# A change to a kernel

A Trainium2 kernel in raw Bass. Each change is traced through the code before it is run; then its result is given, and at the end why.

## The inputs

From the reference program:

~~~python
D_MODEL = 2048
BATCH = 1
SEQ = 256
DEPTH = 1
DEC_BATCH = 8
DEC_SEQ = 4
PAST_LEN = 2048
PAGE_SIZE = 128
LRU_WIDTH = D_MODEL // 2
POOL_WIDTH = D_MODEL - LRU_WIDTH
MIX_WIDTH = LRU_WIDTH + POOL_WIDTH
LRU_HEADS = 8
LRU_HEAD_DIM = LRU_WIDTH // LRU_HEADS
CONV_WIDTH = 4
LRU_C = 8.0
POOL_WINDOWS = (2, 4, 8, 16)
POOL_GROUPS = len(POOL_WINDOWS)
POOL_GROUP_DIM = POOL_WIDTH // POOL_GROUPS
POOL_HIST = max(POOL_WINDOWS) - 1
PEER_HEADS = 8
PEER_NKEYS = 128
PEER_EXPERTS = PEER_NKEYS * PEER_NKEYS
PEER_TOPK = 16
PEER_DKEY = 256
PEER_DHALF = PEER_DKEY // 2
PEER_BLOCK = 128
N_MOD = 6
EPS = 1e-6
kernel_name = 'hymba_rglru_pool_peer_adaln_step'
~~~

The reference program's inputs, by name, type and shape:

~~~text
x_prompt: float32 [1, 256, 2048]
x_sample: float32 [8, 4, 2048]
c_prompt: float32 [1, 2048]
c_sample: float32 [8, 2048]
state_conv: float32 [1, 8, 3, 1024]
state_lru: float32 [1, 8, 1024]
state_pool: float32 [1, 8, 15, 1024]
w_ada: float32 [1, 2048, 12288]
b_ada: float32 [1, 12288]
norm1_g: float32 [1, 2048]
w_in: float32 [1, 2048, 3072]
conv_w: float32 [1, 4, 1024]
conv_b: float32 [1, 1024]
lru_wa: float32 [1, 8, 128, 128]
lru_ba: float32 [1, 8, 128]
lru_wx: float32 [1, 8, 128, 128]
lru_bx: float32 [1, 8, 128]
lru_lambda: float32 [1, 1024]
pool_w: float32 [1, 4, 256, 256]
pool_b: float32 [1, 4, 256]
pool_scale: float32 [1, 1024]
gnorm_lru_g: float32 [1, 1024]
gnorm_pool_g: float32 [1, 1024]
w_out: float32 [1, 2048, 2048]
norm2_g: float32 [1, 2048]
peer_wq: float32 [1, 2048, 2048]
peer_keys: float32 [1, 8, 2, 128, 128]
peer_u: float32 [1, 16384, 2048]
peer_v: float32 [1, 16384, 2048]
final_g: float32 [2048]
~~~

## The kernel

This version passes the check below. Parts that the changes do not touch are left out, as marked.

~~~python
import numpy as np
import concourse.bass as bass
from concourse import mybir
from contextlib import ExitStack, contextmanager
F = mybir.dt.float32
FR = mybir.dt.float32r
I32 = mybir.dt.int32
U32 = mybir.dt.uint32
ALU = mybir.AluOpType
ACT = mybir.ActivationFunctionType
AX = mybir.AxisListType
P = 128
D = 2048
DC = D // P
SEQ = 256
NB, NS = 8, 4
T = SEQ + NB * NS
NC = 1 + NB
LC = 8
CW = 4
# ... lines 21 to 24 left out
CS = CW - 1 + NS
CAT = CW - 1 + SEQ
CL = CAT + NB * CS
XL = CL - (CW - 1)
PS = HIST + NS
PAT = HIST + SEQ
PL = PAT + NB * PS
PAIRS = [(a, TOPK // (a + 1)) for a in range(8)]
NCAND = sum(n for _, n in PAIRS) + 8
TT = 3
TP = TT * P
# ... lines 36 to 46 stand in the diff
M0 = A5 + DC
ZP = NZ + 2 * DC
EG = 8
NG = P // EG
NU = M0 + 2 * P
NPOOL = 2 * EG
TCH = 16
NCH = T // TCH
_z = [ORDER.index(("z", n)) for n in range(NZ)]
# ... lines 56 to 62 stand in the diff
    return M0 + 2 * EG + 2 * EG * g if g < NG - 1 else NU - EG
def lows(u):
    return u + 1 - (NPOOL if u >= M0 else 0)
VCOLS = [("b_ada", 96), ("norm1", DC), ("norm2", DC), ("final", DC), ("gn_lru", LC), ("gn_pool", LC),
# ... lines 67 to 69 left out
for _n, _w in VCOLS:
# ... lines 71 to 73 left out
NHIST = LC * NB * (CW - 1) + LC * NB * HIST
class Chain:
    def __init__(self, eng, sem):
        self.eng, self.sem, self.n, self.base = eng, sem, 0, None
    def done(self, ins):
        ins.then_inc(self.sem, 1)
        self.n += 1
    def wait(self):
        self.eng.wait_ge(self.sem, self.n if self.base is None else self.base + (self.n - self.start))
    def link(self, ins):
        self.done(ins)
        self.wait()
# ... lines 86 to 95 left out
def at_least(eng, sem, value):
    if not isinstance(value, int) or value > 0:
        eng.wait_ge(sem, value)
# ... lines 99 to 102 left out
def hybrid_step(nc, w_stream, vecs_d, c_d, hist_d, x_d, lruw_d, poolw_d, keys_d,
                o_y, o_conv, o_lru, o_pool):
    ctx = ExitStack()
    with ctx:
        def sb(name, shape, dt=F, scope=None):
            return (scope or ctx).enter_context(nc.sbuf_tensor(name, shape, dt))
        def sem(name):
            return ctx.enter_context(nc.semaphore(name))
        raw = sb("raw", [P, RAW, 2048])
        w_hi = sb("w_hi", [P, SPL, 2048], FR)
        w_lo = sb("w_lo", [P, SPL, 2048], FR)
        act_hi = sb("act_hi", [P, DC, T], FR)
        act_lo = sb("act_lo", [P, DC, T], FR)
        x = sb("x", [P, DC, T])
        vecs = sb("vecs", [P, NV])
        mod = sb("mod", [P, 6, DC, NC])
        scale1 = sb("scale1", [P, DC, NC])
        scale2 = sb("scale2", [P, DC, NC])
# ... lines 121 to 124 left out
        rstd = sb("rstd", [P, 2, T])
        soft = sb("soft", [P, 6, LC])
# ... lines 127 to 137 left out
        gw_lo = sb("gw_lo", [P, 2, EG, T], FR)
# ... lines 139 to 144 left out
        def bank(b, n=512, at=0):
            return ps[:, b * 512 + at:b * 512 + at + n]
        def vec(name):
            o, w = VOFF[name]
            return vecs[:, o:o + w]
# ... lines 150 to 165 left out
        gate, hist = view(gate_o, LC, T), view(gate_o, NHIST)
        xc_f, sB = view(xc_o, LC, CL), view(xc_o, 6, PL)
        ra_f, dd = view(ra_o, LC, CL), view(ra_o, LC, T)
        ii_f, sA = view(ii_o, LC, CL), view(ii_o, LC, PL)
        xc, ra, ii = xc_f[:, :, 0:XL], ra_f[:, :, 0:XL], ii_f[:, :, 0:XL]
        poolw = view(wts_o, 4, 2, 2 * P)
        lruw = view(wts_o, 2, LC, P)
        tanhs = ucat[:, :, 0:XL]
        y_pool, y_lru = view(pcat_o, LC, T), view(ucat_o, LC, T)
        ysq = view(ra_o, 2 * LC, T)
        work1 = view(xc_o, DC, T)
        work2 = view(pcat_o, DC, T)
# ... lines 178 to 205 left out
        one1 = view(carve(4 * 8 * P), 4, 8, P)
        one2 = view(carve(4 * 8 * P), 4, 8, P)
        assert at[0] <= idT_end - 3 * T
# ... lines 209 to 214 stand in the diff
        consts = sem("consts")
        csil_ready, chi_ready, clo_ready = sem("csil_ready"), sem("chi_ready"), sem("clo_ready")
        sq_ready, stat_ready, std_ready, rstd_ready = sem("sq_ready"), sem("stat_ready"), sem("std_ready"), sem("rstd_ready")
        row_ready = sem("row_ready")
        lo_pool = sem("lo_pool")
        modT_done, mod_ready = sem("modT_done"), sem("mod_ready")
        bank_free = [sem("bank0_free"), sem("bank1_free")]
        t_ready, ahi_ready, alo_ready = sem("t_ready"), sem("ahi_ready"), sem("alo_ready")
        hist_ready = sem("hist_ready")
        gate_ready = sem("gate_ready")
        states_saved, pool_saved = sem("states_saved"), sem("pool_saved")
        d_ready, pool_mm, ypool_ready = sem("d_ready"), sem("pool_mm"), sem("ypool_ready")
        conv_ready, lru_mm, sig_ready, loga_ready = sem("conv_ready"), sem("lru_mm"), sem("sig_ready"), sem("loga_ready")
        tanh_ready, a_ready, var_ready, mult_ready = sem("tanh_ready"), sem("a_ready"), sem("var_ready"), sem("mult_ready")
        soft_a, soft_b, soft_c = sem("soft_a"), sem("soft_b"), sem("soft_c")
        scan_ready, hl_saved = sem("scan_ready"), sem("hl_saved")
# ... lines 231 to 245 left out
        def by_seq(t, start, step):
            return t[:, :, start:start + NB * step].rearrange("p c (b k) -> p c b k", k=step)
        def wait_evacuated(eng, n):
            eng.wait_ge(bank_free[0], n // 2)
            eng.wait_ge(bank_free[1], n // 2)
        block = ctx.enter_context(nc.Block())
        @block.sync
        def _(sp):
            for u in range(RAW):
                sp.dma_start(raw[:, u, :], w_stream[u]).then_inc(raw_in[u], 16)
            for u in range(RAW, M0 + NPOOL + RAW):
                if u - RAW < M0:
                    sp.wait_ge(lo_ready, lows(u - RAW))
                else:
                    sp.wait_ge(lo_pool, u - RAW - M0 + 1)
                sp.dma_start(raw[:, u % RAW, :], w_stream[u]).then_inc(raw_in[u % RAW], 16)
            u0 = M0 + NPOOL
            with sp.Fori(0, (NU - u0) // RAW - 1) as i:
                for k in range(RAW):
                    sp.wait_ge(lo_ready, i * RAW + lows(u0 + k))
                    sp.dma_start(raw[:, k, :], w_stream[i * RAW + (u0 + RAW + k)]).then_inc(raw_in[k], 16)
            sp.wait_ge(states_saved, 2)
# ... lines 268 to 275 left out
        def _(pool):
            ch = Chain(pool, pool_steps)
            nc.gpsimd.memset(csplit[:, :].bitcast(F), 0.0).then_inc(consts, 1)
# ... lines 279 to 281 left out
                           allow_small_or_imprecise_dtypes=True).then_inc(consts, 1)
            ch.link(nc.gpsimd.memset(ident[:, :], 0.0))
# ... lines 284 to 290 stand in the diff
                nc.gpsimd.tensor_copy(ucat[:, c, CAT:CL].rearrange("p (b k) -> p b k", k=CS)[:, :, 0:CW - 1],
                                      hist_conv[:, c]).then_inc(hist_ready, 1)
# ... lines 293 to 297 left out
            nc.gpsimd.tensor_copy(o_cv[:, :, 0, :], ucat[:, :, SEQ:SEQ + CW - 1]).then_inc(states_saved, 1)
            nc.gpsimd.tensor_copy(o_cv[:, :, 1:, :], by_seq(ucat, CAT, CS)[:, :, :, NS:]).then_inc(states_saved, 1)
            pool.wait_ge(scan_ready, LC)
            nc.gpsimd.tensor_copy(o_hl[:, :, 0], xc[:, :, SEQ - 1]).then_inc(hl_saved, 1)
            nc.gpsimd.tensor_copy(o_hl[:, :, 1:], by_seq(xc_f, CAT, CS)[:, :, :, NS - 1]).then_inc(hl_saved, 1)
            def pair_indices(i):
# ... lines 304 to 306 left out
                for a, n in PAIRS:
                    o = sum(m for b, m in PAIRS if b < a)
                    nc.gpsimd.tensor_tensor(cidx[0:r, :, o:o + n], topf[0:r, :, 0, a:a + 1].to_broadcast([r, HEADS, n]),
                                            topf[0:r, :, 1, 0:n], ALU.add).then_inc(cidx_ready, 1)
                nc.gpsimd.tensor_tensor(cidx[0:r, :, NCAND - 8:], topf[0:r, :, 0, 8:TOPK],
                                        topf[0:r, :, 1, 0:1].to_broadcast([r, HEADS, 8]), ALU.add).then_inc(cidx_ready, 1)
            def lo_group(g):
# ... lines 314 to 319 stand in the diff
            lo_group(0)
            pair_indices(1)
            lo_group(1)
            pair_indices(2)
            def times_gates(i):
                for h in range(4):
                    pool.wait_ge(pairs_ready, i * 4 + (h + 1))
                    g = idT[:, 2, bass.ds(i * 32 + 8 * h, 8)].unsqueeze(2).to_broadcast([P, 8, P])
                    nc.gpsimd.tensor_tensor(one2[:, h], one2[:, h], g, ALU.mult).then_inc(onehots_ready, 1)
# ... lines 329 to 331 left out
        def _(act):
            ch = Chain(act, act_steps)
            act.dma_start(c_ap := view(gate_o + NHIST, DC, NC), c_d).then_inc(in_c, 16)
            act.dma_start(vecs[:, :], vecs_d).then_inc(in_vecs, 16)
# ... lines 336 to 354 stand in the diff
                nc.scalar.activation(out, bank(bank_no, T), ACT.Sqrt, bias=epsc[:, :], scale=1.0 / width).then_inc(std_ready, 1)
            hi(0)
# ... lines 357 to 361 left out
            nc.scalar.activation(cpart[:, :, 0:NC], csil, ACT.Copy).then_inc(chi_ready, 1)
            def rows(part, base, bs):
# ... lines 364 to 380 stand in the diff
            nc.scalar.activation(soft[:, 2, :], soft[:, 1, :], ACT.Ln, bias=1.0).then_inc(soft_a, 1)
            def lru_weights():
                act.wait_ge(pool_mm, LC)
                act.dma_start(lruw, lruw_d).then_inc(in_lruw, 16)
            def lru_gate(c):
# ... lines 386 to 401 stand in the diff
                for back, bs in ((0, (0, 1)), (1, (2, 3))):
                    k = ORDER[u - back]
                    if k[0] == "ada" and k[2] == DC - 1 and u - back >= 2 * DC and u < O0 - 1:
                        act.wait_ge(pe_unit, u - back + 1)
                        rows(k[1], 4, bs)
                for f in extra.get(u, []):
# ... lines 408 to 431 stand in the diff
            wait_evacuated(act, NZ + DC)
# ... lines 433 to 441 stand in the diff
                    hi_next(Q0, i, 4, k)
            def score_rows(i):
# ... lines 444 to 450 left out
            def exps(i):
                r = P if i < TT - 1 else T - (TT - 1) * P
                act.wait_ge(dif_ready, i + 1)
                nc.scalar.activation(best[0:r], best[0:r], ACT.Exp).then_inc(exp_ready, 1)
            def early_tiles(g):
                for k in range(EG):
                    u = u_unit(g) + k
                    hi(u + 1)
                    act.wait_ge(pe_unit, u + 1)
                    nc.scalar.activation(gelq[:, g * EG + k, :], bank(k % 2, T), ACT.Gelu_apprx_tanh).then_inc(bank_free[k % 2], 1)
# ... lines 461 to 463 left out
            act.wait_ge(pe_unit, A5 + DC)
# ... lines 465 to 472 left out
            def gate_chunks(i):
                for c in range(2):
                    at_least(act, stage_out[c], i * 16)
                    for h in range(2):
                        for q in range(2):
                            act.wait_ge(gmm[2 * c + h][q], i + 1)
                            t0 = 8 * h + 4 * q
                            nc.scalar.activation(stage[:, c, :, t0:t0 + 4].rearrange("p n t -> p t n"),
                                                 bank(4 + 2 * h + q).rearrange("p (t n) -> p t n", n=P),
                                                 ACT.Copy).then_inc(gcopied, 1)
# ... lines 483 to 485 left out
            def load_gates(g, par):
                act.dma_start(gates_in[:, par], gates_dram.rearrange("c p (g k) t -> g p c (k t)", k=EG)[g]
                              ).then_inc(gate_in[par], 16)
# ... lines 489 to 491 left out
            def expert_tiles(hi_of, u, tile, par):
                for k in range(EG):
                    hi_of(k)
                    act.wait_ge(pe_unit, u(k) + 1)
                    nc.scalar.activation(gel[:, k % 2, :], bank(k % 2, T), ACT.Gelu_apprx_tanh).then_inc(bank_free[k % 2], 1)
                    act.wait_ge(prod_done, tile(k) + 1)
                    nc.scalar.activation(gw_hi[:, par, k, :], prod[:, k % 2, :], ACT.Copy).then_inc(gwhi_ready, 1)
            load_gates(1, 1)
            for t in range(2 * EG):
                act.wait_ge(prod_done, t + 1)
                nc.scalar.activation(gw_hi[:, t // EG, t % EG, :], prod[:, t % 2, :], ACT.Copy).then_inc(gwhi_ready, 1)
# ... lines 503 to 512 left out
            nc.scalar.activation(acc[:, :, :], x[:, :, :], ACT.Square).then_inc(sq_ready, 1)
            stats(5, rstd[:, 0, :], D, 6)
        @block.vector
        def _(dve):
            ch = Chain(dve, dve_steps)
            link = ch.link
            V = nc.vector
# ... lines 520 to 539 stand in the diff
            lo(0)
            dve.wait_ge(chi_ready, 1)
            csil = view(gate_o + NHIST + DC * NC, DC, NC)
            V.tensor_tensor(cpart[:, :, NC:], csil, cpart[:, :, 0:NC].bitcast(F), ALU.subtract).then_inc(clo_ready, 1)
            dve.wait_ge(in_vecs, 16)
            bias = vec("b_ada").rearrange("p (m c) -> p m c", m=6)
            def mod_part(m, base):
                dve.wait_ge(modT_done, 4 * m + 4)
                mt = bank(base, DC * 2 * NC).rearrange("p (c n) -> p c n", n=2 * NC)
                link(V.tensor_tensor(mod[:, m, :, :], mt[:, :, 0:NC], bias[:, m, :].unsqueeze(2).to_broadcast([P, DC, NC]), ALU.add))
                V.tensor_tensor(mod[:, m, :, :], mod[:, m, :, :], mt[:, :, NC:2 * NC], ALU.add).then_inc(mod_ready, 1)
                if m in (1, 4):
                    dve.wait_ge(mod_ready, m + 1)
                    s, g = (scale1, "norm1") if m == 1 else (scale2, "norm2")
                    link(V.tensor_scalar(s[:, :, :], mod[:, m, :, :], 1.0, None, ALU.add))
# ... lines 555 to 568 stand in the diff
                win = WINDOWS[g]
                p = pcat[:, 2 * g:2 * g + 2, :]
                d = dd[:, 2 * g:2 * g + 2, :]
                s = s[:, c0:c0 + 2, :]
# ... lines 573 to 585 left out
                ch.wait()
# ... lines 587 to 621 left out
            def pool_out(c):
                dve.wait_ge(pool_saved, 16)
                dve.wait_ge(pool_mm, c + 1)
                V.tensor_scalar(y_pool[:, c, :], bank(2 + c % 2, T), vec("pool_b")[:, c:c + 1], vec("pool_s")[:, c:c + 1],
                                ALU.add, ALU.mult).then_inc(ypool_ready, 1)
# ... lines 627 to 630 left out
            extra = {}
            def at_unit(u, *fs):
                extra[u] = extra.get(u, []) + list(fs)
# ... lines 634 to 637 left out
            at_unit(z8 + 8, sums16)
            at_unit(z8 + 9, softplus8)
            for c in range(LC):
# ... lines 641 to 653 stand in the diff
                k = ORDER[u - 3]
                if k[0] == "ada" and k[2] == DC - 1 and u - 3 >= 2 * DC:
                    mod_part(k[1], 4)
# ... lines 657 to 689 stand in the diff
                                       in1=x[:, c, 0:SEQ], op0=ALU.mult, op1=ALU.add)
                tmp = rstd[:, 1, 0:NB * NS].rearrange("p (b t) -> p b t", t=NS)
                link(V.tensor_tensor(tmp, src[:, SEQ:T].rearrange("p (b t) -> p b t", t=NS),
                                     mod[:, m, c, 1:].unsqueeze(2).to_broadcast([P, NB, NS]), ALU.mult))
                V.tensor_tensor(xs, xs, tmp, ALU.add).then_inc(ready, 1)
            with ch.loop(0, DC // 4, 4) as i:
                for k in range(4):
                    lo_next(O0, i, 4, k)
                    dve.wait_ge(pe_unit, i * 4 + (O0 + k + 1))
                    dve.wait_ge(bank_free[1 - k % 2], i * 2 + (NZ + k + 1) // 2)
# ... lines 700 to 710 stand in the diff
                    dve.wait_ge(pe_unit, i * 4 + (Q0 + k + 1))
                    V.tensor_copy(qT[:, i * 4 + k, 0:T], bank(k % 2, T)).then_inc(bank_free[k % 2], 1)
# ... lines 713 to 719 left out
            def route(i, between):
# ... lines 721 to 727 left out
                ch.wait()
                V.tensor_scalar(topf[0:r, :, 0, :], topi[0:r, :, 0, :].bitcast(U32), float(P), None, ALU.mult).then_inc(lists_ready, 1)
# ... lines 730 to 738 left out
                ch.wait()
# ... lines 740 to 814 left out
            def add_up(lo_of, unit, units, uses):
                for b in range(4):
                    dve.wait_ge(vbank_free[b], uses + 1)
                for k in range(EG):
                    lo_of(k)
                    dve.wait_ge(vhalf_done, units + (k + 1))
                    for h in range(2):
                        c = 2 * k + h
                        if h == 1:
                            dve.wait_ge(pe_unit, unit + (k + 1))
                        V.tensor_tensor(acc[:, c, :], acc[:, c, :], bank(2 + c % 4, T), ALU.add).then_inc(vbank_free[c % 4], 1)
# ... lines 826 to 844 left out
            V.tensor_tensor(xs, xs, accs, ALU.add).then_inc(x2_ready, 1)
# ... lines 846 to 848 left out
            for c in range(DC):
                n = V.scalar_tensor_tensor(out=acc[:, c, :], in0=x[:, c, :], scalar=vec("final")[:, c:c + 1],
                                           in1=rstd[:, 0, :], op0=ALU.mult, op1=ALU.mult)
            n.then_inc(out_ready, 1)
# ... lines 853 to 869 stand in the diff
                pe.wait_ge(sq_ready, n)
                for c in range(chunks):
                    i = mm(bank(b, T), ones[:, :], src[:, c, :], start=c == 0, stop=c == chunks - 1)
                i.then_inc(stat_ready, 1)
# ... lines 874 to 887 stand in the diff
                    pe.wait_ge(row_ready, 4 * m + b + 1)
                    for c in range(4):
                        n = nc.tensor.transpose(bank(base, 2 * NC, (4 * b + c) * 2 * NC),
                                                modrow[0:2 * NC, b % 2, c * P:(c + 1) * P], ident[0:2 * NC, 0:2 * NC])
# ... lines 892 to 907 stand in the diff
                pe.wait_ge(d_ready, g + 1)
                if c >= 2:
                    pe.wait_ge(ypool_ready, c - 1)
# ... lines 911 to 913 left out
            def lru_mm_of(c):
                pe.wait_ge(in_lruw, 16)
                pe.wait_ge(ypool_ready, LC)
                pe.wait_ge(conv_ready, c + 1)
                if c >= 1:
                    pe.wait_ge(sig_ready, c)
# ... lines 920 to 937 stand in the diff
                        turn_rows(k[1], 4, bs)
# ... lines 939 to 951 stand in the diff
                r = P if t < TT - 1 else T - (TT - 1) * P
                at_least(pe, score_copied, t)
# ... lines 954 to 956 left out
            def transposes(t):
# ... lines 958 to 960 left out
                for j in range(3):
                    n = nc.tensor.transpose(bank(2 + t % 2, r, j * r), sel[0:r, j, :], ident[0:r, 0:r])
                n.then_inc(selT_done, 1)
# ... lines 964 to 972 stand in the diff
            for k in range(DC):
                ada_unit(A5 + k, 5, k, 0)
            turn_rows(5, 0, range(4))
            scores(1)
            pe.wait_ge(mod_ready, 6)
# ... lines 978 to 980 left out
            def dense_gates(i):
                for h in range(4):
                    pe.wait_ge(onehots_ready, i * 4 + (h + 1))
                    for q in range(2):
                        b = 2 * h + q
                        at_least(pe, gcopied, i * 8 + (b - 3))
                        for t in range(4):
                            n = mm(bank(4 + b % 4, P, t * P), one1[:, h, 4 * q + t, :], one2[:, h, 4 * q + t, :],
                                   start=True, stop=True)
                        n.then_inc(gmm[h][q], 1)
# ... lines 991 to 1011 stand in the diff
                for j in range(2):
                    second_product(i * (4 * EG) + v_unit(j), i * (2 * EG) + j * EG, j, i * (DC // 2) + j * DC // 4)
# ... lines 1014 to 1017 left out
def kernel(**inputs):
# ... lines 1019 to 1029 left out
    ada = a["w_ada"][0].reshape(DC, P, 6, 2048).transpose(2, 0, 1, 3)
# ... lines 1031 to 1041 left out
    h0 = a["state_lru"][0].reshape(NB, LC, P).transpose(2, 1, 0).reshape(P, -1)
# ... lines 1043 to 1071 left out
~~~

## The check

Each version is built for the chip and then run in the instruction-level simulator with its race detector on. The run must end, and the outputs must be finite and agree with the reference within bounds. A version can fail by a data race, a semaphore race, a deadlock, NaN or inf, wrong values, a read of memory that it has not written, or a refusal by the build. The simulator fills memory that was never written with NaN and refuses most reads of bytes that still belong to an earlier tile. The race detector takes semaphore waits and drains, with what follows from them, as order. Queue order serves between TensorE's matmuls and transposes, except in the row-tile case below; on another engine it does not order a compute instruction's write after an earlier compute instruction's read, whatever the distance. It also counts as data races, when nothing orders them, two engines on one PSUM bank and 32-partition quadrant, reads included; two matmuls from different row tiles of one tiling mode into one bank and quadrant; and two Pool instructions in which different Q7 cores both read or both write the same 16 partitions, the cores being counted from each operand's start partition. A wait on an engine's compute instruction covers its earlier compute instructions. Most reads of SBUF or PSUM bytes last written under another tensor's name are refused, padding included.

## Change 1, to the kernel above

~~~diff
--- before.py
+++ after.py
@@ -36,11 +36,15 @@
 RAW, SPL = 4, 2
 NZ = 24
 ORDER = [("ada", m, k) for m in range(2) for k in range(DC)]
+_ada = [("ada", m, k) for m in range(2, 5) for k in range(DC)]
+ORDER += _ada[:4]
+_a = 4
 for _b in range(8):
-    _zs = [("z", 3 * _b + _j) for _j in range(3)]
-    _as = [("ada", 2 + _b // 4, 4 * (_b % 4) + _k) for _k in range(4)]
+    _n = 3 if _b < 4 else 4
+    _zs, _as = [("z", 3 * _b + _j) for _j in range(3)], _ada[_a:_a + _n]
+    _a += _n
     ORDER += _zs + _as if _b < 7 else _as + _zs
-ORDER += [("ada", 4, k) for k in range(DC)]
+ORDER += _ada[_a:]
 O0 = len(ORDER)
 Q0 = O0 + DC
 A5 = Q0 + DC
@@ -56,7 +60,11 @@
 POOL_AT = [_z[16] + 1 + (c + 1) // 2 for c in range(8)]
 LRUW_AT = POOL_AT[7] + 1
 CONV_AT = [_z[16] - 1 + c for c in range(8)]
-LRU_AT = [_z[19] + 1 + (3 * c) // 2 for c in range(8)]
+LRU_AT = [LRUW_AT + 2 + (5 * c) // 4 for c in range(8)]
+TAIL_AT = _z[23] + 1
+NQ = 4
+T1, T2, T3 = NQ, NQ + 2, 2 * NQ + 2
+L1, L2, L3 = NQ, NQ + 1, 2 * NQ + 1
 def u_unit(g):
     return M0 + EG * g if g < 2 else M0 + 2 * EG * g - EG
 def v_unit(g):
@@ -209,6 +217,7 @@
         gelq = acc
         raw_in = [sem(f"raw_in{i}") for i in range(RAW)]
         hi_ready, lo_ready = sem("hi_ready"), sem("lo_ready")
+        pe_hi = sem("pe_hi")
         pe_unit = sem("pe_unit")
         in_vecs, in_c, in_hist, in_x, in_lruw, in_poolw, in_keys = (
             sem(n) for n in ("in_vecs", "in_c", "in_hist", "in_x", "in_lruw", "in_poolw", "in_keys"))
@@ -284,7 +293,7 @@
             nc.gpsimd.affine_select(out=ident[:, :], in_=ident[:, :], compare_op=ALU.not_equal, fill=1.0,
                                     base=0, pattern=[[-1, P]], channel_multiplier=1).then_inc(consts, 1)
             pool.wait_ge(in_hist, 16)
-            pool.wait_ge(alo_ready, 1)
+            pool.wait_ge(alo_ready, L1)
             nc.gpsimd.memset(ucat[:, :, 0:CW - 1], 0.0).then_inc(hist_ready, 1)
             nc.gpsimd.memset(pcat[:, :, 0:HIST], 0.0).then_inc(hist_ready, 1)
             for c in range(LC):
@@ -314,6 +323,7 @@
                 for u in range(u_unit(g), u_unit(g) + EG):
                     s = u % RAW
                     pool.wait_ge(hi_ready, u + 1)
+                    pool.wait_ge(pe_unit, u - SPL + 1)
                     nc.gpsimd.tensor_tensor(w_lo[:, s % SPL, :], raw[:, s, :], w_hi[:, s % SPL, :].bitcast(F),
                                             ALU.subtract).then_inc(lo_pool, 1)
             pair_indices(0)
@@ -336,19 +346,25 @@
             act.dma_start(x[:, :, :], x_d).then_inc(in_x, 16)
             act.dma_start(hist, hist_d).then_inc(in_hist, 16)
             act.dma_start(poolw, poolw_d).then_inc(in_poolw, 16)
-            def hi(u, slot=None):
-                s = (u if slot is None else slot) % RAW
-                if slot is None:
-                    act.wait_ge(raw_in[s], 16 * (u // RAW + 1))
-                    if u >= SPL:
-                        act.wait_ge(pe_unit, u - SPL + 1)
-                    nc.scalar.activation(w_hi[:, s % SPL, :], raw[:, s, :], ACT.Copy).then_inc(hi_ready, 1)
+            def low_made(u, i=0, per=0):
+                if M0 <= u < M0 + NPOOL and isinstance(i, int):
+                    act.wait_ge(lo_pool, u - M0 + 1)
+                else:
+                    act.wait_ge(lo_ready, i * per + lows(u))
+            def hi(u):
+                s = u % RAW
+                act.wait_ge(raw_in[s], 16 * (u // RAW + 1))
+                if u >= SPL:
+                    act.wait_ge(pe_hi, u - SPL + 1)
+                    low_made(u - SPL)
+                nc.scalar.activation(w_hi[:, s % SPL, :], raw[:, s, :], ACT.Copy).then_inc(hi_ready, 1)
             def hi_at(u, slot, u4):
                 act.wait_ge(raw_in[slot], u4 * 16 + 16)
-                at_least(act, pe_unit, u + (1 - SPL))
+                act.wait_ge(pe_hi, u + (1 - SPL))
                 nc.scalar.activation(w_hi[:, slot % SPL, :], raw[:, slot, :], ACT.Copy).then_inc(hi_ready, 1)
             def hi_next(u0, i, per, k):
                 n = u0 + k + 1
+                low_made(n - SPL, i, per)
                 hi_at(i * per + n, n % RAW, i * (per // RAW) + n // RAW)
             def stats(n, out, width, bank_no):
                 act.wait_ge(stat_ready, n)
@@ -364,17 +380,31 @@
                 for b in bs:
                     at_least(act, modT_done, 4 * part + b - 1)
                     nc.scalar.activation(modrow[0:2 * NC, b % 2, :], bank(base + b)[0:2 * NC, :], ACT.Copy).then_inc(row_ready, 1)
+            def x_squares():
+                act.wait_ge(in_x, 16)
+                nc.scalar.activation(work1, x[:, :, :], ACT.Square).then_inc(sq_ready, 1)
+            def high_quarters(before, between=lambda q: None):
+                for q in range(NQ):
+                    c = slice(q * DC // NQ, (q + 1) * DC // NQ)
+                    act.wait_ge(t_ready, before + q + 1)
+                    nc.scalar.activation(act_hi[:, c, :], work2[:, c, :], ACT.Copy).then_inc(ahi_ready, 1)
+                    between(q)
             for u in range(2 * DC):
                 hi(u + 1)
-                m, k = u // DC, u % DC
-                if k == DC - 1:
+                if u == 4:
+                    x_squares()
+                if u == 8:
+                    stats(1, rstd[:, 0, :], D, 2)
+                if u == DC - 1:
                     act.wait_ge(pe_unit, u + 1)
-                    rows(m, 4, range(4))
-            act.wait_ge(in_x, 16)
-            nc.scalar.activation(work1, x[:, :, :], ACT.Square).then_inc(sq_ready, 1)
-            stats(1, rstd[:, 0, :], D, 2)
-            act.wait_ge(t_ready, 1)
-            nc.scalar.activation(act_hi[:, :, :], work2, ACT.Copy).then_inc(ahi_ready, 1)
+                    rows(0, 4, (0, 1))
+                if u == DC:
+                    rows(0, 4, (2, 3))
+                if u == 2 * DC - 1:
+                    act.wait_ge(pe_unit, u + 1)
+                    rows(1, 0, range(4))
+            hi(2 * DC + 1)
+            high_quarters(0, lambda q: hi(2 * DC + 2) if q == 1 else None)
             act.wait_ge(in_vecs, 16)
             ch.link(nc.scalar.activation(soft[:, 0, :], vec("lam"), ACT.Abs))
             ch.link(nc.scalar.activation(soft[:, 1, :], soft[:, 0, :], ACT.Exp, scale=-1.0))
@@ -386,16 +416,46 @@
                 act.wait_ge(lru_mm, c + 1)
                 nc.scalar.activation(ra[:, c, :], bank(2, XL), ACT.Sigmoid, bias=vec("ba")[:, c:c + 1]).then_inc(act_steps, 1)
                 nc.scalar.activation(ii[:, c, :], bank(3, XL), ACT.Sigmoid, bias=vec("bx")[:, c:c + 1]).then_inc(sig_ready, 1)
+            def tanh_exp():
+                act.wait_ge(loga_ready, 1)
+                act.wait_ge(states_saved, 2)
+                nc.scalar.activation(tanhs, ra, ACT.Tanh, scale=-1.0).then_inc(tanh_ready, 1)
+                act.wait_ge(tanh_ready, 1)
+                nc.scalar.activation(ra, ra, ACT.Exp).then_inc(a_ready, 1)
+            def gate_gelu():
+                wait_evacuated(act, NZ)
+                nc.scalar.activation(gate, gate, ACT.Gelu_apprx_tanh).then_inc(gate_ready, 1)
+            def multiplier():
+                act.wait_ge(var_ready, 1)
+                nc.scalar.activation(xc, xc, ACT.Sqrt).then_inc(mult_ready, 1)
+            def group_squares(n, y):
+                act.wait_ge(ypool_ready, LC + (n == 0))
+                nc.scalar.activation(ysq[:, n * LC:(n + 1) * LC, :], y, ACT.Square).then_inc(sq_ready, 1)
+            def group_high(n, y):
+                act.wait_ge(t_ready, T1 + n + 1)
+                nc.scalar.activation(act_hi[:, n * LC:(n + 1) * LC, :], y, ACT.Copy).then_inc(ahi_ready, 1)
             extra = {}
-            extra[LRUW_AT] = [lru_weights]
+            def at_unit(u, f):
+                extra[u] = extra.get(u, []) + [f]
+            at_unit(LRUW_AT, lru_weights)
             for c in range(LC):
-                extra[LRU_AT[c]] = extra.get(LRU_AT[c], []) + [lambda c=c: lru_gate(c)]
+                at_unit(LRU_AT[c], lambda c=c: lru_gate(c))
+            at_unit(TAIL_AT, tanh_exp)
+            at_unit(TAIL_AT + 1, multiplier)
+            at_unit(TAIL_AT + 2, gate_gelu)
+            at_unit(TAIL_AT + 6, lambda: group_squares(0, y_lru))
+            at_unit(TAIL_AT + 7, lambda: group_squares(1, y_pool))
+            at_unit(TAIL_AT + 9, lambda: stats(2, rstd[:, 0, :], D // 2, 2))
+            at_unit(TAIL_AT + 9, lambda: stats(3, rstd[:, 1, :], D // 2, 3))
+            at_unit(TAIL_AT + 11, lambda: group_high(0, y_lru))
+            at_unit(TAIL_AT + 12, lambda: group_high(1, y_pool))
             for u in range(2 * DC, O0):
-                hi(u + 1)
-                kind = ORDER[u]
+                if u > 2 * DC + 1:
+                    hi(u + 1)
+                kind = ORDER[u - 1]
                 if kind[0] == "z" and kind[1] >= 16:
                     n = kind[1]
-                    act.wait_ge(pe_unit, u + 1)
+                    act.wait_ge(pe_unit, u)
                     if n == 16:
                         act.wait_ge(hist_ready, 2 + 2 * LC)
                     nc.scalar.activation(gate[:, n - 16, :], bank(n % 2, T), ACT.Copy).then_inc(bank_free[n % 2], 1)
@@ -408,24 +468,6 @@
                     f()
             act.wait_ge(pe_unit, O0)
             rows(4, 4, range(4))
-            act.wait_ge(loga_ready, 1)
-            act.wait_ge(states_saved, 2)
-            nc.scalar.activation(tanhs, ra, ACT.Tanh, scale=-1.0).then_inc(tanh_ready, 1)
-            act.wait_ge(tanh_ready, 1)
-            nc.scalar.activation(ra, ra, ACT.Exp).then_inc(a_ready, 1)
-            act.wait_ge(bank_free[0], NZ // 2)
-            act.wait_ge(bank_free[1], NZ // 2)
-            nc.scalar.activation(gate, gate, ACT.Gelu_apprx_tanh).then_inc(gate_ready, 1)
-            act.wait_ge(var_ready, 1)
-            nc.scalar.activation(xc, xc, ACT.Sqrt).then_inc(mult_ready, 1)
-            act.wait_ge(ypool_ready, LC + 1)
-            nc.scalar.activation(ysq[:, 0:LC, :], y_lru, ACT.Square).then_inc(sq_ready, 1)
-            nc.scalar.activation(ysq[:, LC:, :], y_pool, ACT.Square).then_inc(sq_ready, 1)
-            stats(2, rstd[:, 0, :], D // 2, 2)
-            stats(3, rstd[:, 1, :], D // 2, 3)
-            act.wait_ge(t_ready, 3)
-            nc.scalar.activation(act_hi[:, 0:LC, :], y_lru, ACT.Copy).then_inc(ahi_ready, 1)
-            nc.scalar.activation(act_hi[:, LC:, :], y_pool, ACT.Copy).then_inc(ahi_ready, 1)
             with act.Fori(0, DC // 4) as i:
                 for k in range(4):
                     hi_next(O0, i, 4, k)
@@ -433,9 +475,8 @@
             act.wait_ge(hl_saved, 2)
             nc.scalar.activation(work1, x[:, :, :], ACT.Square).then_inc(sq_ready, 1)
             stats(4, rstd[:, 0, :], D, 2)
-            act.wait_ge(t_ready, 4)
-            nc.scalar.activation(act_hi[:, :, :], work2, ACT.Copy).then_inc(ahi_ready, 1)
-            act.wait_ge(alo_ready, 3)
+            high_quarters(T2)
+            act.wait_ge(alo_ready, L3)
             act.dma_start(keysT, keys_d).then_inc(in_keys, 16)
             with act.Fori(0, DC // 4) as i:
                 for k in range(4):
@@ -520,20 +561,40 @@
             def lo(u):
                 s = u % RAW
                 dve.wait_ge(hi_ready, u + 1)
+                at_least(dve, pe_unit, u - SPL + 1)
                 V.tensor_tensor(w_lo[:, s % SPL, :], raw[:, s, :], w_hi[:, s % SPL, :].bitcast(F), ALU.subtract).then_inc(lo_ready, 1)
             def lo_next(u0, i, per, k):
                 n = u0 + k + 1
                 s = n % RAW
                 dve.wait_ge(hi_ready, i * per + (n + 1))
+                dve.wait_ge(pe_unit, i * per + (n - SPL + 1))
                 V.tensor_tensor(w_lo[:, s % SPL, :], raw[:, s, :], w_hi[:, s % SPL, :].bitcast(F), ALU.subtract).then_inc(lo_ready, 1)
-            def modulate(src, rs, scale, shift, out, ready):
-                link(V.tensor_tensor(out, src, rs.unsqueeze(1).to_broadcast([P, DC, T]), ALU.mult))
-                os = out[:, :, SEQ:T].rearrange("p c (b t) -> p c b t", t=NS)
-                for c in range(DC):
-                    ch.done(V.tensor_scalar(out[:, c, 0:SEQ], out[:, c, 0:SEQ], scale[:, c, 0:1], shift[:, c, 0:1],
-                                            ALU.mult, ALU.add))
-                link(V.tensor_tensor(os, os, scale[:, :, 1:].unsqueeze(3).to_broadcast([P, DC, NB, NS]), ALU.mult))
-                V.tensor_tensor(os, os, shift[:, :, 1:].unsqueeze(3).to_broadcast([P, DC, NB, NS]), ALU.add).then_inc(ready, 1)
+            def normed(out):
+                link(V.tensor_tensor(out, x[:, :, :], rstd[:, 0, :].unsqueeze(1).to_broadcast([P, DC, T]), ALU.mult))
+            def modulate_quarters(out, scale, shift, before, lows_before, normed_too, between):
+                def quarter(q):
+                    c0, n = q * DC // NQ, DC // NQ
+                    o = out[:, c0:c0 + n, :]
+                    if normed_too:
+                        link(V.tensor_tensor(o, x[:, c0:c0 + n, :], rstd[:, 0, :].unsqueeze(1).to_broadcast([P, n, T]), ALU.mult))
+                    os = o[:, :, SEQ:T].rearrange("p c (b t) -> p c b t", t=NS)
+                    for c in range(c0, c0 + n):
+                        ch.done(V.tensor_scalar(out[:, c, 0:SEQ], out[:, c, 0:SEQ], scale[:, c, 0:1], shift[:, c, 0:1],
+                                                ALU.mult, ALU.add))
+                    link(V.tensor_tensor(os, os, scale[:, c0:c0 + n, 1:].unsqueeze(3).to_broadcast([P, n, NB, NS]), ALU.mult))
+                    V.tensor_tensor(os, os, shift[:, c0:c0 + n, 1:].unsqueeze(3).to_broadcast([P, n, NB, NS]), ALU.add).then_inc(t_ready, 1)
+                def low(q):
+                    c = slice(q * DC // NQ, (q + 1) * DC // NQ)
+                    dve.wait_ge(ahi_ready, before + q + 1)
+                    dve.wait_ge(t_ready, before + q + 1)
+                    V.tensor_tensor(act_lo[:, c, :], out[:, c, :], act_hi[:, c, :].bitcast(F), ALU.subtract).then_inc(alo_ready, 1)
+                quarter(0)
+                for q in range(1, NQ):
+                    quarter(q)
+                    low(q - 1)
+                    between(q)
+                low(NQ - 1)
+                dve.wait_ge(alo_ready, lows_before + NQ)
             def inv_std(n, r):
                 dve.wait_ge(std_ready, n)
                 link(V.reciprocal(r, r))
@@ -555,14 +616,13 @@
                     link(V.tensor_tensor(s[:, :, :], s[:, :, :], vec(g).unsqueeze(2).to_broadcast([P, DC, NC]), ALU.mult))
             for u in range(2 * DC):
                 lo(u + 1)
-                if u % DC == DC - 1:
-                    mod_part(u // DC, 4)
-            inv_std(1, rstd[:, 0, :])
-            modulate(x[:, :, :], rstd[:, 0, :], scale1, mod[:, 0], work2, t_ready)
-            dve.wait_ge(ahi_ready, 1)
-            dve.wait_ge(t_ready, 1)
-            V.tensor_tensor(act_lo[:, :, :], work2, act_hi[:, :, :].bitcast(F), ALU.subtract).then_inc(alo_ready, 1)
-            dve.wait_ge(alo_ready, 1)
+                if u == 9:
+                    inv_std(1, rstd[:, 0, :])
+                    normed(work2)
+                if u == DC + 2:
+                    mod_part(0, 4)
+            mod_part(1, 0)
+            modulate_quarters(work2, scale1, mod[:, 0], 0, 0, False, lambda q: lo(2 * DC + q) if q < 3 else None)
             def double(dst, src, d0, s0, n, by, fr):
                 link(V.tensor_tensor(dst[:, d0:d0 + n, fr:PL], src[:, s0:s0 + n, fr:PL], src[:, s0:s0 + n, fr - by:PL - by], ALU.add))
             def pooled(g, s, c0):
@@ -641,13 +701,55 @@
                 at_unit(POOL_AT[c] + 1, lambda c=c: pool_out(c))
                 at_unit(CONV_AT[c], lambda c=c: conv(c))
                 at_unit(LRU_AT[c] + 1, lambda c=c: log_a(c))
+            def recurrence_input():
+                dve.wait_ge(a_ready, 1)
+                link(V.tensor_tensor(xc, ra, ra, ALU.mult))
+                V.scalar_tensor_tensor(out=xc, in0=xc, scalar=1.0, in1=tanhs, op0=ALU.add, op1=ALU.mult).then_inc(var_ready, 1)
+            def times_multiplier():
+                dve.wait_ge(mult_ready, 1)
+                link(V.memset(xc[:, :, 0:1], 1.0))
+                link(V.tensor_tensor(ii, ii, xc, ALU.mult))
+                border = CAT - 1
+                ch.done(V.memset(by_seq(ra_f, border, CS)[:, :, :, 0], 0.0))
+                link(V.tensor_copy(by_seq(ii_f, border, CS)[:, :, :, 0], vec("h0").rearrange("p (c b) -> p c b", b=NB)))
+            def scan(c):
+                V.tensor_tensor_scan(xc[:, c, :], ra[:, c, :], ii[:, c, :], 0.0, ALU.mult, ALU.add).then_inc(scan_ready, 1)
+            def times_gate():
+                dve.wait_ge(scan_ready, LC)
+                dve.wait_ge(gate_ready, 1)
+                link(V.tensor_tensor(y_lru[:, :, 0:SEQ], xc[:, :, 0:SEQ], gate[:, :, 0:SEQ], ALU.mult))
+                V.tensor_tensor(by_seq(y_lru, SEQ, NS), by_seq(xc_f, CAT, CS)[:, :, :, 0:NS], by_seq(gate, SEQ, NS),
+                                ALU.mult).then_inc(ypool_ready, 1)
+            def group_norm(n_, y, g, r):
+                inv_std(n_, rstd[:, r, :])
+                for c in range(LC):
+                    n = V.scalar_tensor_tensor(out=y[:, c, :], in0=y[:, c, :], scalar=vec(g)[:, c:c + 1],
+                                               in1=rstd[:, r, :], op0=ALU.mult, op1=ALU.mult)
+                n.then_inc(t_ready, 1)
+            def group_lows():
+                dve.wait_ge(t_ready, T2)
+                dve.wait_ge(ahi_ready, T2)
+                link(V.tensor_tensor(act_lo[:, 0:LC, :], y_lru, act_hi[:, 0:LC, :].bitcast(F), ALU.subtract))
+                V.tensor_tensor(act_lo[:, LC:, :], y_pool, act_hi[:, LC:, :].bitcast(F), ALU.subtract).then_inc(alo_ready, 1)
+            def loga_done():
+                V.tensor_copy(soft[:, 0, 0:1], soft[:, 5, 0:1]).then_inc(loga_ready, 1)
+            at_unit(LRU_AT[7] + 2, loga_done)
+            at_unit(TAIL_AT, recurrence_input)
+            at_unit(TAIL_AT + 2, times_multiplier)
+            for c in range(LC):
+                at_unit(TAIL_AT + 3 + c // 4, lambda c=c: scan(c))
+            at_unit(TAIL_AT + 5, times_gate)
+            at_unit(TAIL_AT + 10, lambda: group_norm(2, y_lru, "gn_lru", 0))
+            at_unit(TAIL_AT + 11, lambda: group_norm(3, y_pool, "gn_pool", 1))
+            at_unit(TAIL_AT + 13, group_lows)
             for u in range(2 * DC, O0):
-                lo(u + 1)
-                kind = ORDER[u]
+                if u > 2 * DC + 1:
+                    lo(u + 1)
+                kind = ORDER[u - 1]
                 if kind[0] == "z" and kind[1] < 16:
                     n = kind[1]
                     dst, start, step = (pcat, PAT, PS) if n < 8 else (ucat, CAT, CS)
-                    dve.wait_ge(pe_unit, u + 1)
+                    dve.wait_ge(pe_unit, u)
                     V.tensor_copy(dst[:, n % 8, step - NS:step - NS + SEQ], bank(n % 2, SEQ))
                     V.tensor_copy(dst[:, n % 8, start:start + NB * step].rearrange("p (b k) -> p b k", k=step)[:, :, step - NS:],
                                   bank(n % 2, NB * NS, SEQ).rearrange("p (b t) -> p b t", t=NS)).then_inc(bank_free[n % 2], 1)
@@ -657,33 +759,6 @@
                 for f in extra.get(u, []):
                     f()
             mod_part(4, 4)
-            V.tensor_copy(soft[:, 0, 0:1], soft[:, 5, 0:1]).then_inc(loga_ready, 1)
-            dve.wait_ge(a_ready, 1)
-            link(V.tensor_tensor(xc, ra, ra, ALU.mult))
-            V.scalar_tensor_tensor(out=xc, in0=xc, scalar=1.0, in1=tanhs, op0=ALU.add, op1=ALU.mult).then_inc(var_ready, 1)
-            dve.wait_ge(mult_ready, 1)
-            link(V.memset(xc[:, :, 0:1], 1.0))
-            link(V.tensor_tensor(ii, ii, xc, ALU.mult))
-            border = CAT - 1
-            ch.done(V.memset(by_seq(ra_f, border, CS)[:, :, :, 0], 0.0))
-            link(V.tensor_copy(by_seq(ii_f, border, CS)[:, :, :, 0], vec("h0").rearrange("p (c b) -> p c b", b=NB)))
-            for c in range(LC):
-                V.tensor_tensor_scan(xc[:, c, :], ra[:, c, :], ii[:, c, :], 0.0, ALU.mult, ALU.add).then_inc(scan_ready, 1)
-            dve.wait_ge(scan_ready, LC)
-            dve.wait_ge(gate_ready, 1)
-            link(V.tensor_tensor(y_lru[:, :, 0:SEQ], xc[:, :, 0:SEQ], gate[:, :, 0:SEQ], ALU.mult))
-            V.tensor_tensor(by_seq(y_lru, SEQ, NS), by_seq(xc_f, CAT, CS)[:, :, :, 0:NS], by_seq(gate, SEQ, NS),
-                            ALU.mult).then_inc(ypool_ready, 1)
-            for n_, y, g, r in ((2, y_lru, "gn_lru", 0), (3, y_pool, "gn_pool", 1)):
-                inv_std(n_, rstd[:, r, :])
-                for c in range(LC):
-                    n = V.scalar_tensor_tensor(out=y[:, c, :], in0=y[:, c, :], scalar=vec(g)[:, c:c + 1],
-                                               in1=rstd[:, r, :], op0=ALU.mult, op1=ALU.mult)
-                n.then_inc(t_ready, 1)
-            dve.wait_ge(t_ready, 3)
-            dve.wait_ge(ahi_ready, 3)
-            link(V.tensor_tensor(act_lo[:, 0:LC, :], y_lru, act_hi[:, 0:LC, :].bitcast(F), ALU.subtract))
-            V.tensor_tensor(act_lo[:, LC:, :], y_pool, act_hi[:, LC:, :].bitcast(F), ALU.subtract).then_inc(alo_ready, 1)
             def residual(c, src, m, ready):
                 xs = x[:, c, SEQ:T].rearrange("p (b t) -> p b t", t=NS)
                 V.scalar_tensor_tensor(out=x[:, c, 0:SEQ], in0=src[:, 0:SEQ], scalar=mod[:, m, c, 0:1],
@@ -700,11 +775,7 @@
                     residual(i * 4 + k, bank(k % 2, T), 2, bank_free[k % 2])
             wait_evacuated(dve, NZ + DC)
             inv_std(4, rstd[:, 0, :])
-            modulate(x[:, :, :], rstd[:, 0, :], scale2, mod[:, 3], work2, t_ready)
-            dve.wait_ge(ahi_ready, 4)
-            dve.wait_ge(t_ready, 4)
-            V.tensor_tensor(act_lo[:, :, :], work2, act_hi[:, :, :].bitcast(F), ALU.subtract).then_inc(alo_ready, 1)
-            dve.wait_ge(alo_ready, 3)
+            modulate_quarters(work2, scale2, mod[:, 3], T2, L2, True, lambda q: None)
             with dve.Fori(0, DC // 4) as i:
                 for k in range(4):
                     lo_next(Q0, i, 4, k)
@@ -853,17 +924,26 @@
         @block.tensor
         def _(pe):
             mm = nc.tensor.matmul
-            def wait_unit(u):
-                if M0 <= u < M0 + NPOOL:
+            def hi_there(u):
+                pe.wait_ge(hi_ready, u + 1)
+            def lo_there(u):
+                if isinstance(u, int) and M0 <= u < M0 + NPOOL:
                     pe.wait_ge(lo_pool, u - M0 + 1)
                 else:
-                    pe.wait_ge(lo_ready, lows(u))
-            def project(slot, b):
+                    pe.wait_ge(lo_ready, u + 1 if isinstance(u, int) and u < M0 else u + (1 - NPOOL))
+            def project(u, slot, b, quarters=None):
                 s = slot % SPL
+                hi_there(u)
                 for c in range(DC):
                     w = slice(c * P, (c + 1) * P)
+                    if quarters is not None and c % (DC // NQ) == 0:
+                        pe.wait_ge(alo_ready, quarters + c // (DC // NQ) + 1)
                     mm(bank(b, T), w_hi[:, s, w], act_hi[:, c, :], start=c == 0, stop=False)
-                    mm(bank(b, T), w_hi[:, s, w], act_lo[:, c, :], start=False, stop=False)
+                    n = mm(bank(b, T), w_hi[:, s, w], act_lo[:, c, :], start=False, stop=False)
+                n.then_inc(pe_hi, 1)
+                lo_there(u)
+                for c in range(DC):
+                    w = slice(c * P, (c + 1) * P)
                     n = mm(bank(b, T), w_lo[:, s, w], act_hi[:, c, :], start=False, stop=c == DC - 1)
                 n.then_inc(pe_unit, 1)
             def sums(n, src, chunks, b):
@@ -874,14 +954,19 @@
             pe.wait_ge(consts, 5)
             pe.wait_ge(clo_ready, 1)
             def ada_unit(u, m, k, base):
-                wait_unit(u)
-                if k == 0:
-                    at_least(pe, row_ready, 4 * m)
-                    at_least(pe, mod_ready, m)
-                for w, first in ((w_hi, True), (w_lo, False)):
+                hi_there(u)
+                if k == 0 and m in (2, 3, 4):
+                    last = 0 if m == 2 else m - 1
+                    pe.wait_ge(row_ready, 4 * last + 4)
+                    pe.wait_ge(mod_ready, last + 1)
+                for w, there in ((w_hi, None), (w_lo, lo_there)):
+                    if there:
+                        there(u)
                     for b in range(4):
                         n = mm(bank(base + b), csplit[:, k * 2 * NC:k * 2 * NC + P], w[:, u % SPL, b * 512:(b + 1) * 512],
-                               start=k == 0 and first, stop=k == DC - 1 and not first)
+                               start=k == 0 and not there, stop=k == DC - 1 and there is not None)
+                    if not there:
+                        n.then_inc(pe_hi, 1)
                 n.then_inc(pe_unit, 1)
             def turn_rows(m, base, bs):
                 for b in bs:
@@ -892,16 +977,19 @@
                     n.then_inc(modT_done, 1)
             for u in range(2 * DC):
                 m, k = u // DC, u % DC
-                ada_unit(u, m, k, 4)
-                if k == DC - 1:
-                    turn_rows(m, 4, range(4))
-            sums(1, work1, DC, 2)
+                ada_unit(u, m, k, 4 * (1 - m))
+                if u == 6:
+                    sums(1, work1, DC, 2)
+                if u == DC:
+                    turn_rows(0, 4, (0, 1))
+                if u == DC + 1:
+                    turn_rows(0, 4, (2, 3))
+            turn_rows(1, 0, range(4))
             def projections(first, count, before):
                 with pe.Fori(0, count // 4) as i:
                     for k in range(4):
-                        pe.wait_ge(lo_ready, i * 4 + (first + k + 1))
                         pe.wait_ge(bank_free[k % 2], i * 2 + (before // 2 + k // 2))
-                        project(k, k % 2)
+                        project(i * 4 + (first + k), k, k % 2)
             def pool_mm_of(c):
                 g, j = c // 2, c % 2
                 pe.wait_ge(in_poolw, 16)
@@ -920,18 +1008,20 @@
                 mm(bank(2, XL), lruw[:, 0, c, :], xc[:, c, :], start=True, stop=True)
                 mm(bank(3, XL), lruw[:, 1, c, :], xc[:, c, :], start=True, stop=True).then_inc(lru_mm, 1)
             extra = {}
+            extra[TAIL_AT + 7] = [lambda: sums(2, ysq, LC, 2)]
+            extra[TAIL_AT + 8] = [lambda: sums(3, ysq[:, LC:, :], LC, 3)]
             for c in range(LC):
                 extra[POOL_AT[c]] = extra.get(POOL_AT[c], []) + [lambda c=c: pool_mm_of(c)]
                 extra[LRU_AT[c]] = extra.get(LRU_AT[c], []) + [lambda c=c: lru_mm_of(c)]
-            pe.wait_ge(alo_ready, 1)
             for u in range(2 * DC, O0):
                 kind = ORDER[u]
                 if kind[0] == "ada":
                     ada_unit(u, kind[1], kind[2], 4)
                 else:
-                    wait_unit(u)
+                    if kind[1] == 0:
+                        pe.wait_ge(alo_ready, L1)
                     at_least(pe, bank_free[kind[1] % 2], kind[1] // 2)
-                    project(u, kind[1] % 2)
+                    project(u, u, kind[1] % 2)
                 for back, bs in ((1, (0, 1)), (2, (2, 3))):
                     k = ORDER[u - back]
                     if k[0] == "ada" and k[2] == DC - 1 and u - back >= 2 * DC:
@@ -939,13 +1029,13 @@
                 for f in extra.get(u, []):
                     f()
             turn_rows(4, 4, range(4))
-            sums(2, ysq, LC, 2)
-            sums(3, ysq[:, LC:, :], LC, 3)
-            pe.wait_ge(alo_ready, 2)
+            pe.wait_ge(alo_ready, L2)
             projections(O0, DC, NZ)
             sums(4, work1, DC, 2)
-            pe.wait_ge(alo_ready, 3)
-            projections(Q0, DC, NZ + DC)
+            for k in range(4):
+                pe.wait_ge(bank_free[k % 2], (NZ + DC + k) // 2)
+                project(Q0 + k, k, k % 2, L2 if k == 0 else None)
+            projections(Q0 + 4, DC - 4, NZ + DC + 4)
             wait_evacuated(pe, ZP)
             pe.wait_ge(in_keys, 16)
             def scores(t):
@@ -964,9 +1054,8 @@
             def early_product(g, after):
                 for k in range(EG):
                     u = u_unit(g) + k
-                    wait_unit(u)
                     pe.wait_ge(bank_free[k % 2], (ZP + g * EG + k) // 2)
-                    project(u, k % 2)
+                    project(u, u, k % 2)
                     for f in after.get(k, []):
                         f()
             scores(0)
@@ -991,21 +1080,26 @@
             rounds(pe, T // 32, dense_gates)
             def first_product(unit, half):
                 for k in range(EG):
-                    pe.wait_ge(lo_ready, unit + (k + 1 - NPOOL))
                     pe.wait_ge(bank_free[k % 2], half + (ZP // 2 + k // 2))
-                    project(k, k % 2)
+                    project(unit + k, k, k % 2)
             def second_product(unit, tiles, par, uses):
                 pe.wait_ge(gw_ready, tiles + EG)
                 for k in range(EG):
-                    pe.wait_ge(lo_ready, unit + (k + 1 - NPOOL))
                     s = k % SPL
+                    hi_there(unit + k)
                     for h in range(2):
                         b = (2 * k + h) % 4
                         pe.wait_ge(vbank_free[b], uses + ((2 * k + h) // 4 + 1))
                         for e in range(EG):
                             w = slice(e * 2 * P + h * P, e * 2 * P + (h + 1) * P)
                             mm(bank(2 + b, T), w_hi[:, s, w], gw_hi[:, par, e, :], start=e == 0, stop=False)
-                            mm(bank(2 + b, T), w_hi[:, s, w], gw_lo[:, par, e, :], start=False, stop=False)
+                            n = mm(bank(2 + b, T), w_hi[:, s, w], gw_lo[:, par, e, :], start=False, stop=False)
+                    n.then_inc(pe_hi, 1)
+                    lo_there(unit + k)
+                    for h in range(2):
+                        b = (2 * k + h) % 4
+                        for e in range(EG):
+                            w = slice(e * 2 * P + h * P, e * 2 * P + (h + 1) * P)
                             n = mm(bank(2 + b, T), w_lo[:, s, w], gw_hi[:, par, e, :], start=False, stop=e == EG - 1)
                         n.then_inc(vhalf_done if h == 0 else pe_unit, 1)
             with pe.Fori(0, (NG - 2) // 2) as i:
~~~

### Trace

1. The hunks, in order.
- ORDER: four ada units first, then blocks of 3 z + 3 or 4 ada; LRU_AT, TAIL_AT, NQ, T1–T3 and L1–L3 are set.
- Semaphore `pe_hi` is new.
- Pool: hist waits `alo_ready` L1; `lo_group` waits `pe_unit`.
- ACT: `hi`, `hi_at`, `hi_next` wait `pe_hi` and `low_made`; squares, stats, rows and quarters move; the tail becomes functions run at units.
- DVE: `lo`, `lo_next` wait `pe_unit`; `normed`, `modulate_quarters`; evacuation one unit later; the tail at units.
- PE: `hi_there`/`lo_there` replace `wait_unit`; `project`, `ada_unit`, `second_product` finish the high part first; banks 0–3 serve ada m=1; `projections` and the first products pass `u` in.

2. ORDER by hand. Units 0–31 are m=0,1; 32–35 are m=2 k=0..3. The blocks start at 36: z0–2 at 36–38, z3–5 at 42–44, z6–8 at 48–50, z9–11 at 54–56, z12–14 at 60–62, z15–17 at 67–69, z18–20 at 74–76, ada 81–84, z21–23 at 85–87. Ada m=2 ends at 59, m=3 at 84, and m=4 fills 88–103. O0 = 32+24+48 = 104. TAIL_AT = 88 and the last tail unit is 101, inside the loop. LRUW_AT is 74 and LRU_AT runs 76,77,78,79,81,82,83,84. All indices exist.

3. Can `hi(u)` destroy `w_hi` while it is needed? Readers of unit u-2 are the PE's high products, covered by `act.wait_ge(pe_hi, u - SPL + 1)`, and the low-part subtraction, covered by `low_made(u - SPL)`. `w_lo` is protected by DVE's `at_least(dve, pe_unit, u - SPL + 1)`. At u=16 these are `pe_hi`≥15, `lo_ready`≥15, `pe_unit`≥15. This closes the write-after-read side for integer units.

4. Banks in the first phase. Ada m=0 is in 4–7, while `sums(1, work1, DC, 2)` after unit 6 uses bank 2. ACT reads bank 2 at u=8, before it issues hi(16). Unit 16 opens banks 0–3 after `hi_ready`≥17, and a wait on ACT's instruction covers its earlier ones. Unit 32 opens banks 4–7 after `row_ready`≥4 and `mod_ready`≥1, the reads of m=0. Bank 0 goes to z0 only after `alo_ready`≥4, which DVE makes after `mod_part(1, 0)`. No conflict.

5. Does the row exchange stall? At u=15 ACT waits `pe_unit`≥16 and copies rows 0,1; hi(16) is already issued, so PE runs unit 16 and turns them. At u=16 hi(17) precedes rows 2,3, which wait `modT_done` 1 and 2. PE needs hi(17) for unit 17, and has it. At u=31 the four rows alternate with `turn_rows(1, 0, range(4))`. No cycle.

6. Quarters. ACT issues hi(33), then hi(34) after its second quarter. DVE's `between` gives lo(33) at q=1, with `pe_unit`≥32, and lo(34) at q=2, with `pe_unit`≥33. PE can run unit 32, because lo(32) was made at u=31 and unit 32 reads no `act_hi`. `low(1)` needs `ahi_ready`≥2, issued before hi(34). The loops skip u=32 and 33 and resume with 35. Counts: `t_ready` 4, 6, 10; `ahi_ready` the same; `alo_ready` 4, 5, 9, which agree with T1, T2, L1, L2, L3.

7. Evacuation one unit later. z0 at 36 is evacuated by DVE at u=37, after lo(38), which needs `pe_unit`≥37. z2 at 38 waits `bank_free[0]`≥1 and so is served. z23 is evacuated by ACT at 88. Ada m=2 rows are copied at u=59 and 60, turned at 60 and 61, and read by DVE at 62, before unit 63 asks for `mod_ready`≥3. m=3 follows at 84–87, and unit 88 asks for 4. These close.

8. Tail. `loga_done` at 86, tanh and exp at ACT 88, `recurrence_input` at DVE 88, Sqrt at ACT 89, DVE's multiplier at 90, gelu at ACT 90, scans at 91 and 92, gate product at 93, squares at ACT 94 and 95, sums on PE at 95 and 96, stats at ACT 97, norms on DVE at 98 and 99, high parts at ACT 99 and 100, lows at DVE 101. Each wait is met by an earlier unit or by an earlier place in the same unit. `ysq` overwrites `ra`/`ii` after `ypool_ready`≥9, which follows the scans. Some waits of the states copy are in left-out lines. No deadlock shows.

9. PE's wait for the low part. The new test is `pe.wait_ge(lo_ready, u + 1 if isinstance(u, int) and u < M0 else u + (1 - NPOOL))`. The subtraction of NPOOL is right for units after the Pool-made ones, from M0+16. The first and second products use it there: `unit + k + 1 - NPOOL`, equal to the removed lines. Is it right for every register-valued `u`?

10. `projections` calls `project(i * 4 + (first + k), k, k % 2)` inside `pe.Fori`, so `u` is a register expression and not an int. At first = O0 = 104 the units are 104–119, below M0, and no Pool low part has been made. The needed count is u+1; the removed line waited `lo_ready` on `i * 4 + (first + k + 1)`. The else branch gives u-15. For i=0, k=0 it waits 89 where lo(104) is increment 105. In a middle trip, unit 110, it waits 95 instead of 111; at unit 119, 104 instead of 120.

11. Does another wait cover lo(u)? `hi_there(104)` waits `hi_ready`≥105, and ACT's hi(104) has waited only on `low_made(102)`, so lo(102). `alo_ready`≥5 comes from DVE at u=101, before lo(104) at u=103. Unit 103's own wait was `lo_ready`≥104, which is lo(103). `turn_rows(4, ...)` waits on ACT's rows, and ACT takes nothing later from DVE there. `bank_free[0]`≥12 is from z22, long before. So nothing orders lo(104)'s write of `w_lo[:, 0]` before the read `w_lo[:, s, w]` in `project`.

12. Later trips are no better. For unit u, the `bank_free` wait covers DVE's `residual` of unit u-2. Before that residual DVE issued lo(u-1); lo(u) is issued only after it. `hi_ready` u+1 carries only lo(u-2). Hence `w_lo` of u is unordered against PE for every unit of this loop. A PE that runs ahead would also read the stale low part of u-2. The Q0 tail `projections(Q0 + 4, ...)` has the same shortfall; the four unrolled Q0 units are ints and take u+1.

13. Could it be a hang instead? A weaker wait never blocks, and DVE's `pe_unit` waits still advance. The low-part slot was written earlier, so the memory is not unwritten. Values may be slightly wrong or even right, depending on timing, but the detector counts the unordered SBUF write and read.

14. Forecast: steps 3–8 close, and steps 10–12 leave a DVE write and a PE read of `w_lo` unordered from unit 104 on, whatever the schedule. A data race is expected first.

Verdict before the run: it fails with a data race (chance of passing: 4 in 100).

### Result

The version failed with a data race.

~~~text
RaceCondition: Single-core race (core 0)
READ(w_lo) without proper synchronization with prior op WRITE(w_lo) which is DVE instruction #305, but this READ is only synchronized with DVE instructions through #304.
Prior Instruction I-2727 : DVE TensorTensor wait:S[pe_unit]>=103 out=[dt.float32r@w_lo_set:[[4096, 128], [1, 2048]]] in=[dt.float32@raw_set:[[8192, 128], [1, 2048]], dt.float32@w_hi_set:[[4096, 128], [1, 2048]]] op=AluOpType.subtract  update:S[lo_ready]++1
Current Instruction I-6886 :  PE Matmult wait:S[lo_ready]>=R[PE_tmp_6883] out=[dt.float32@ps_set:[[4096, 128], [1, 288]]] in=[dt.float32r@act_hi_set:[[4608, 128], [1, 288]], dt.float32r@w_lo_set:[[4096, 128], [1, 128]]] start_tensor_calc=False stop_tensor_calc=False tile_size=(128, 128) tile_position=(0, 0) 
~~~

## Trying a fix

Steps 9 to 12 found it: `pe_unit`>=103 marks DVE #305 as `lo(104)`, and the PE Matmult's register wait on `lo_ready` is NPOOL short, leaving synchronization at #304. Both `projections` loops need u+1; the product loops keep the subtraction, so only `projections` should pass zero.

~~~diff
--- before.py
+++ after.py
@@ -927,10 +927,10 @@
             def hi_there(u):
                 pe.wait_ge(hi_ready, u + 1)
-            def lo_there(u):
+            def lo_there(u, pooled=NPOOL):
                 if isinstance(u, int) and M0 <= u < M0 + NPOOL:
                     pe.wait_ge(lo_pool, u - M0 + 1)
                 else:
-                    pe.wait_ge(lo_ready, u + 1 if isinstance(u, int) and u < M0 else u + (1 - NPOOL))
-            def project(u, slot, b, quarters=None):
+                    pe.wait_ge(lo_ready, u + 1 if isinstance(u, int) and u < M0 else u + (1 - pooled))
+            def project(u, slot, b, quarters=None, pooled=NPOOL):
                 s = slot % SPL
                 hi_there(u)
@@ -942,5 +942,5 @@
                     n = mm(bank(b, T), w_hi[:, s, w], act_lo[:, c, :], start=False, stop=False)
                 n.then_inc(pe_hi, 1)
-                lo_there(u)
+                lo_there(u, pooled)
                 for c in range(DC):
                     w = slice(c * P, (c + 1) * P)
@@ -990,5 +990,5 @@
                     for k in range(4):
                         pe.wait_ge(bank_free[k % 2], i * 2 + (before // 2 + k // 2))
-                        project(i * 4 + (first + k), k, k % 2)
+                        project(i * 4 + (first + k), k, k % 2, pooled=0)
             def pool_mm_of(c):
                 g, j = c // 2, c % 2
~~~

Each projection at a register-valued unit now waits for `lo_ready` of u+1, the increment of its own low part, in both loops. DVE issues that part once `pe_unit` reaches u-1, before evacuating unit u-1, so no cycle appears. Product loops keep their counts. The remaining risk is a second fault in the large reordering or its left-out lines; the printed tail, quarter and bank counts close by hand, so passing is likely. Chance of passing: 84 in 100.

The patched version passed the check.

The pass confirms that the missing order was the short count in `projections`. The patch cures the fault: both loops wait for `lo_ready` u+1, in time for the low part that they read, and the product loops keep u-15. It restores the removed count and gives up no overlap that was safe, and no part of the change. The two loops were not tested apart, and the patched version was not run on a chip. No further place shows.

## Why change 1 failed

The rule comes from the code: low part `u` is counted as `lo_ready` u+1 below `M0`, where DVE makes every low part. Only after the 16 Pool-made units is it u-15. The removed line `pe.wait_ge(lo_ready, i * 4 + (first + k + 1))` protected these reads before the change.

A chip is exposed too: the Trainium skill's architecture page says that engines synchronize only through semaphores, so the PE can multiply by the stale low part of u-2. Whether it does is not run.

The trace in hindsight. Steps 9 to 11 decided it: the branch for register values, 89 against 105 for unit 104, and the search for another covering wait. Recounted, `ORDER`, the `bank_free` counts, 95 against 111 and 104 against 120 stand. Step 8 rested partly on left-out lines for the states copy. The patched version's pass settles, for the check, the closings of steps 3 to 8. Step 12's second place, `projections(Q0 + 4, ...)`, had the same shortfall; the patched version lacks it, since those units too now wait for u+1.

To carry over. When a wait is moved into a helper that picks its formula by `isinstance(u, int)`, evaluate it for every caller that passes a loop register, and compare each count with the wait line removed there.
